# A change to a kernel

A Trainium2 kernel in Tile for eight cores. Each change is traced through the code before it is run; then its result is given, and at the end why.

## The reference

~~~python
import jax, jax.numpy as jnp
from jax import lax
import numpy as np
D_MODEL = 2048
BATCH = 1
SEQ = 1024
DEPTH = 1
D_MIX = D_MODEL
RWKV_W = D_MIX // 2
HGRN_W = D_MIX - RWKV_W
RWKV_HEAD = 64
RWKV_HEADS = RWKV_W // RWKV_HEAD
HGRN_EXPAND = 128
HGRN_HEADS = HGRN_W // HGRN_EXPAND
HGRN_DV = HGRN_W // HGRN_HEADS
DECAY_LORA = 96
A_LORA = 96
CHUNK = 64
NORM_EPS = 1e-6
LNX_EPS = 64e-5
N_RWKV_COLS = 4 * RWKV_W + DECAY_LORA + A_LORA
N_HGRN_COLS = 4 * HGRN_W
N_IN = N_RWKV_COLS + N_HGRN_COLS
kernel_name = "hymba_rwkv7_hgrn2_layer"
def rmsnorm(x, g, eps=NORM_EPS):
    xf = x.astype(jnp.float32)
    y = xf * lax.rsqrt(jnp.mean(xf * xf, axis=-1, keepdims=True) + eps)
    return (y * g.astype(jnp.float32)).astype(x.dtype)
def token_shift(p):
    return jnp.pad(p[:, :-1], ((0, 0), (1, 0), (0, 0)))
def rwkv7_mix(pr, mu, w0, w2, a0, a2, k_k, k_a, r_k, lnx_w, lnx_b):
    B, T, _ = pr.shape
    H, N = RWKV_HEADS, RWKV_HEAD
    pm = pr + mu * (token_shift(pr) - pr)
    idx = np.cumsum([RWKV_W, RWKV_W, RWKV_W, RWKV_W, DECAY_LORA])
    r, k, v, gate, wd, ad = jnp.split(pm, idx, axis=-1)
    w_log = -jax.nn.softplus(-(w0 + jnp.tanh(wd) @ w2)) - 0.5
    decay = jnp.exp(-jnp.exp(w_log))
    a = jax.nn.sigmoid(a0 + ad @ a2)
    kk = (k * k_k).reshape(B, T, H, N)
    kk = kk / jnp.maximum(jnp.linalg.norm(kk, axis=-1, keepdims=True), 1e-12)
    k = k * (1.0 + (a - 1.0) * k_a)
    hs = lambda z: z.reshape(B, T, H, N)
    r4, k4, v4, d4, a4 = hs(r), hs(k), hs(v), hs(decay), hs(a)
    avec = -kk
    bvec = kk * a4
    def step(S, inp):
        rt, wt, kt, vt, at, bt = inp
        Sa = jnp.einsum('bhvk,bhk->bhv', S, at)
        S = S * wt[:, :, None, :] + Sa[..., None] * bt[:, :, None, :] + vt[..., None] * kt[:, :, None, :]
        y = jnp.einsum('bhvk,bhk->bhv', S, rt)
        return S, y
    tm = lambda z: jnp.transpose(z, (1, 0, 2, 3))
    S0 = jnp.zeros((B, H, N, N), jnp.float32)
    _, y = lax.scan(step, S0, (tm(r4), tm(d4), tm(k4), tm(v4), tm(avec), tm(bvec)))
    y = jnp.transpose(y, (1, 0, 2, 3))
    mean = jnp.mean(y, axis=-1, keepdims=True)
    var = jnp.mean(jnp.square(y - mean), axis=-1, keepdims=True)
    y = (y - mean) * lax.rsqrt(var + LNX_EPS)
    y = y.reshape(B, T, RWKV_W) * lnx_w + lnx_b
    bonus = jnp.sum(r4 * k4 * r_k, axis=-1, keepdims=True) * v4
    y = y + bonus.reshape(B, T, RWKV_W)
    return y * jax.nn.silu(gate)
def hgrn2_mix(ph, lb, norm_g):
    B, T, _ = ph.shape
    H, DK, DV, C = HGRN_HEADS, HGRN_EXPAND, HGRN_DV, CHUNK
    nC = T // C
    q, f_raw, i, gate = jnp.split(ph, 4, axis=-1)
    f = lb + (1.0 - lb) * jax.nn.sigmoid(f_raw)
    k = 1.0 - f
    logf = jnp.log(f)
    def chunked(z, d):
        return jnp.transpose(z.reshape(B, nC, C, H, d), (1, 0, 3, 2, 4))
    qc, kc, vc = chunked(q, DK), chunked(k, DK), chunked(i, DV)
    Gc = jnp.cumsum(chunked(logf, DK), axis=-2)
    causal = (jnp.arange(C)[:, None] >= jnp.arange(C)[None, :])[None, None, :, :, None]
    def step(S, inp):
        qt, kt, vt, Gt = inp
        G_last = Gt[:, :, -1, :]
        inter = jnp.einsum('bhtk,bhkv->bhtv', qt * jnp.exp(Gt), S)
        Dlt = Gt[:, :, :, None, :] - Gt[:, :, None, :, :]
        E = jnp.where(causal, jnp.exp(jnp.where(causal, Dlt, 0.0)), 0.0)
        A = jnp.einsum('bhtk,bhsk,bhtsk->bhts', qt, kt, E)
        intra = jnp.einsum('bhts,bhsv->bhtv', A, vt)
        kdec = kt * jnp.exp(G_last[:, :, None, :] - Gt)
        S = S * jnp.exp(G_last)[..., None] + jnp.einsum('bhsk,bhsv->bhkv', kdec, vt)
        return S, inter + intra
    S0 = jnp.zeros((B, H, DK, DV), jnp.float32)
    _, o = lax.scan(step, S0, (qc, kc, vc, Gc))
    o = jnp.transpose(o, (1, 0, 3, 2, 4)).reshape(B, T, H, DV)
    o = o * lax.rsqrt(jnp.mean(o * o, axis=-1, keepdims=True) + NORM_EPS)
    o = o.reshape(B, T, HGRN_W) * norm_g
    return o * jax.nn.silu(gate)
def setup_float32(seed: int = 0) -> dict:
    key = jax.random.key(0)
    ks = jax.random.split(key, 20)
    f32 = jnp.float32
    nrm = lambda k, s, sc: (jax.random.normal(k, s, f32) * sc)
    return {
        "x": nrm(ks[0], (BATCH, SEQ, D_MODEL), 1.0),
        "norm_g": 1.0 + nrm(ks[1], (DEPTH, D_MODEL), 0.02),
        "w_in": nrm(ks[2], (DEPTH, D_MODEL, N_IN), D_MODEL ** -0.5),
        "mu": jax.random.uniform(ks[3], (DEPTH, N_RWKV_COLS), f32, 0.0, 1.0),
        "w0": jax.random.uniform(ks[4], (DEPTH, RWKV_W), f32, -4.0, 0.0),
        "w2": nrm(ks[5], (DEPTH, DECAY_LORA, RWKV_W), 0.1),
        "a0": nrm(ks[6], (DEPTH, RWKV_W), 0.1),
        "a2": nrm(ks[7], (DEPTH, A_LORA, RWKV_W), 0.1),
        "k_k": 0.85 + nrm(ks[8], (DEPTH, RWKV_W), 0.02),
        "k_a": 1.0 + nrm(ks[9], (DEPTH, RWKV_W), 0.02),
        "r_k": nrm(ks[10], (DEPTH, RWKV_HEADS, RWKV_HEAD), 0.1),
        "lnx_w": 1.0 + nrm(ks[11], (DEPTH, RWKV_W), 0.02),
        "lnx_b": nrm(ks[12], (DEPTH, RWKV_W), 0.01),
        "hgrn_norm_g": 1.0 + nrm(ks[13], (DEPTH, HGRN_W), 0.02),
        "lb_param": nrm(ks[14], (DEPTH + 1, HGRN_W), 0.1),
        "w_out": nrm(ks[15], (DEPTH, D_MIX, D_MODEL), D_MIX ** -0.5),
        "final_g": 1.0 + nrm(ks[16], (D_MODEL,), 0.02),
    }
def reference_float32(x, norm_g, w_in, mu, w0, w2, a0, a2, k_k, k_a, r_k, lnx_w, lnx_b,
              hgrn_norm_g, lb_param, w_out, final_g):
    f32 = jnp.float32
    lbs = jnp.cumsum(jax.nn.softmax(lb_param.astype(f32), axis=0), axis=0)
    h = x
    for l in range(DEPTH):
        hn = rmsnorm(h, norm_g[l])
        p = (hn @ w_in[l]).astype(f32)
        pr, ph = p[..., :N_RWKV_COLS], p[..., N_RWKV_COLS:]
        y_r = rwkv7_mix(pr, mu[l].astype(f32), w0[l].astype(f32), w2[l].astype(f32),
                        a0[l].astype(f32), a2[l].astype(f32), k_k[l].astype(f32),
                        k_a[l].astype(f32), r_k[l].astype(f32), lnx_w[l].astype(f32),
                        lnx_b[l].astype(f32))
        y_h = hgrn2_mix(ph, lbs[l], hgrn_norm_g[l].astype(f32))
        y = jnp.concatenate([y_r, y_h], axis=-1).astype(h.dtype)
        h = h + y @ w_out[l]
    return rmsnorm(h, final_g)
_first_inputs = setup_float32
def setup_float32(seed=0):
    import zlib
    import numpy as np
    out = dict(_first_inputs(seed))
    spreads = {}
    factors = {'a0': 4.554,
     'k_k': 8.0,
     'k_a': 8.0,
     'lnx_w': 8.0,
     'lnx_b': 8.0,
     'hgrn_norm_g': 7.459,
     'final_g': 2.899}
    for name, (base, spread) in spreads.items():
        noise = np.random.default_rng([zlib.crc32(name.encode()), seed]).standard_normal(out[name].shape)
        drawn = base * np.exp(spread * noise) if base else spread * noise
        out[name] = __import__('jax').numpy.asarray(drawn.astype(out[name].dtype))
    for name, factor in factors.items():
        out[name] = (out[name] * factor).astype(out[name].dtype)
    return out
_narrow_inputs = setup_float32
def setup_float32(seed=0):
    out = dict(_narrow_inputs(seed))
    wider = {'k_k': 11.39,
     'k_a': 3.76,
     'lnx_w': 5.09,
     'lnx_b': 10.34,
     'hgrn_norm_g': 4.25,
     'final_g': 3.26}
    for name, times in wider.items():
        mean = out[name].mean()
        out[name] = (mean + times * (out[name] - mean)).astype(out[name].dtype)
    return out
_drawn_inputs = setup_float32
def setup_float32(seed=0):
    import zlib
    import numpy as np
    out = dict(_drawn_inputs(seed))
    spreads = {}
    factors = {}
    for name, (base, spread) in spreads.items():
        noise = np.random.default_rng([zlib.crc32(name.encode()), seed]).standard_normal(out[name].shape)
        drawn = base * np.exp(spread * noise) if base else spread * noise
        out[name] = __import__('jax').numpy.asarray(drawn.astype(out[name].dtype))
    for name, factor in factors.items():
        out[name] = (out[name] * factor).astype(out[name].dtype)
    return out
def setup_inputs():
    return {k: jnp.asarray(v).astype(jnp.bfloat16) for k, v in setup_float32(0).items()}
def reference(**inputs):
    out = reference_float32(**{k: v.astype(jnp.float32) for k, v in inputs.items()})
    return jax.tree.map(lambda v: v.astype(jnp.bfloat16), out)
~~~

## The kernel

This version passes the check below. Parts that the changes do not touch are left out, as marked.

~~~python
from contextlib import ExitStack
from concourse import mybir
import concourse.bass as bass
from concourse.kernels.custom_comms.mesh import (
    tile_mesh_allgather_device,
    tile_mesh_alltoall_device,
)
F32 = mybir.dt.float32
BF = mybir.dt.bfloat16
AF = mybir.ActivationFunctionType
OP = mybir.AluOpType
RG = [list(range(8))]
ALL = ("core_a", "core_b", "hbm")
RK_COLS = 4096 + 192
NORM_EPS = 1e-6
LNX_EPS = 64e-5
C_W = 0.6065306597126334
def input_shard_spec():
    return {
        "w0": (None, ALL),
        "w2": (None, None, ALL),
        "a0": (None, ALL),
# ... lines 23 to 33 left out
def kernel(tc, ins, outs):
    nc = tc.nc
    V, A, G, T, S = nc.vector, nc.scalar, nc.gpsimd, nc.tensor, nc.sync
    pid = nc.partition_id()
    x, w_in, out = ins["x"], ins["w_in"], outs[0]
    NS = mybir.DependencyInfo(mybir.DependencyClass.NoSync, mybir.DependencyReason.SCHED_ONLY)
    SY = mybir.DependencyInfo(mybir.DependencyClass.Sync, mybir.DependencyReason.DATA)
    with ExitStack() as es:
        cp = es.enter_context(tc.sbuf_pool(name="const", bufs=1))
        pp = es.enter_context(tc.psum_pool(name="psum", bufs=1))
        def C(shape, dt, name):
            return cp.tile(shape, dt, name=name)
        def H(shape, dt, name, bufs=1, tag=None):
            return hp.tile(shape, dt, name=name, tag=tag or name, bufs=bufs)
        def P(shape, dt, name, tag):
            return pp.tile(shape, dt, name=name, tag=tag, bufs=2)
        yr0 = C([128, 8192], BF, "yr0")
        wo = C([128, 16, 256], BF, "wo")
        xres = C([128, 8, 256], BF, "xres")
        fg = C([128, 256], BF, "fg")
        def flat(t):
            return t[:].rearrange("p a b -> p (a b)")
# ... lines 56 to 65 left out
        def load_w(j):
            base = j * 1024 if j < 4 else RK_COLS + (j - 4) * 1024
            return S.dma_start(out=ws[j][:], in_=w_v[:, :, bass.ds(pid * 128 + base, 128)])
# ... lines 69 to 83 left out
        a2s = C([96, 128], BF, "a2s")
        def sel(ap, pattern, base, cm, op=OP.is_ge, fill=0.0):
            return G.affine_select(ap, ap, pattern, op, fill, base=base, channel_multiplier=cm)
        def grp(ap, g, lo, hi):
            ng = 128 // g
            n = ap.shape[1] // ng
            sel(ap, [[-g, ng], [0, n]], -lo, 1)
            return sel(ap, [[g, ng], [0, n]], hi - 1, -1)
# ... lines 92 to 103 left out
        for d_, s_ in ploads[6:] + [(w2s[:], ins["w2"][0]), (a2s[:], ins["a2"][0])]:
            ld = A.dma_start(out=d_, in_=s_)
            tc.add_manual_dep(ld.ins, sq_i.ins.name, NS, reason="the norm goes first")
# ... lines 107 to 136 left out
        hna_t = [cp.tile([128, 8256], BF, name=f"hna{h}") for h in range(2)]
        hna0 = hna_t[0][:, 0:8192].rearrange("p (g r k j) -> p g r k j", g=2, r=8, k=16)
        hna1 = hna_t[1][:, 0:8192].rearrange("p (r k j) -> p r k j", r=8, k=16)
        def gather(dst, src, stream):
            tile_mesh_allgather_device(tc, dst, src, "R P F -> S P R F", replica_groups=RG, stream=stream)
        def full(name, v, dt=BF):
            t = C([128, 128], dt, name)
            G.memset(t[:], v)
            return t
# ... lines 146 to 151 left out
        LEVELS = (2, 4, 8, 16, 32, 64)
# ... lines 153 to 185 left out
        for ty in range(2):
# ... lines 187 to 195 left out
        tc.add_manual_dep(ld.ins, lor_i.ins.name, SY, reason="the gathers go first")
# ... lines 197 to 199 left out
        for ty in range(2):
            V.memset(lraw[ty][:, 0:1], 0.0)
        def lora_unpack(h):
            for ty in range(2):
                o = lraw[ty][:, 1 + 512 * h : 513 + 512 * h]
                if h == 0:
                    c = V.tensor_copy(
                        o.rearrange("p (g r j) -> p g r j", g=2, r=8),
                        lora[0:96, :, ty, 0:64].rearrange("p r (g j) -> p g r j", g=2),
                    )
                else:
                    c = V.tensor_copy(o.rearrange("p (r j) -> p r j", j=64), lora[0:96, :, ty, 64:128])
            return c
        lora_first = lora_unpack(0)
        for j in (2, 5, 4):
            ld = load_w(j)
            tc.add_manual_dep(ld.ins, lora_first.ins.name, SY, reason="the gathers go first")
        hn1_go = G.tensor_copy(hn1[0:1, 0, 0:1], hn1[0:1, 0, 0:1])
        tc.add_manual_dep(hn1_go.ins, ld.ins.name, SY, reason="after the sections needed before it")
# ... lines 219 to 221 left out
        for j in (6, 3, 7):
            ld = load_w(j)
            tc.add_manual_dep(ld.ins, hn1_in.ins.name, SY, reason="the gathers go first")
        m_h = {}
        for m in (8, 4):
            m_h[m] = C([128, 128], BF, f"m_h{m}")
            ms = G.memset(m_h[m][:], 0.0)
            if m == 8:
                tc.add_manual_dep(ms.ins, lora_first.ins.name, SY, reason="the gathers go first")
            else:
                tc.add_manual_dep(ms.ins, mask_i.ins.name, NS, reason="in order")
            G.memset(m_h[m][:].rearrange("p (g j) -> p g j", j=2 * m)[:, :, m : 2 * m], 1.0)
            mask_i = grp(m_h[m][:], 2 * m, 0, m)
        m_d4 = C([128, 128], BF, "m_d4")
        ms = G.memset(m_d4[:], 1.0)
        tc.add_manual_dep(ms.ins, mask_i.ins.name, NS, reason="in order")
# ... lines 238 to 252 left out
        def pc(i):
            return par[:, i : i + 1]
        def dc(i):
            return der[:, i : i + 1]
# ... lines 257 to 259 left out
        for h in range(2):
# ... lines 261 to 263 left out
            for ty in range(2):
                cur = lraw[ty][:, 1 + 512 * h : 513 + 512 * h]
                d = yr0[0:96, 6144 + 1024 * ty + 512 * h : 6144 + 1024 * ty + 512 * h + 512]
                V.tensor_tensor(d, lraw[ty][:, 512 * h : 512 + 512 * h], cur, OP.subtract)
                dve_i = V.scalar_tensor_tensor(d, d, par[0:96, 4 + ty : 5 + ty], cur, OP.mult, OP.add)
                lmix.append(d)
            phase_a.append(A.activation(lmix[0], lmix[0], AF.Tanh))
            pw = P([128, 512], F32, "pw", "hg")
            T.matmul(pw[:], lhsT=w2s[:], rhs=lmix[0], start=True, stop=True)
            V.memset(lw_h[h][:, :, 0:1], 0.0)
            lwv = lw_h[h][:, :, 1:129]
            phase_a.append(A.activation(lwv, pw[:].rearrange("p (b t) -> p b t", b=4), AF.Tanh, scale=0.5, bias=dc(4)))
            lw_aff.append(V.tensor_scalar(lwv, lwv, 0.5, 0.5, OP.mult, OP.add))
            pa = P([128, 512], F32, "pa", "hg")
            T.matmul(pa[:], lhsT=a2s[:], rhs=lmix[1], start=True, stop=True)
            phase_a.append(A.activation(ta_h[h][:], pa[:], AF.Tanh, scale=0.5, bias=dc(5)))
        for i_ in lw_aff:
            tc.add_manual_dep(i_.ins, dve_i.ins.name, NS, reason="lora first")
        pre6 = A.preload_act_table_set("natural_log_exp_and_others")
        for a_ in phase_a:
            tc.add_manual_dep(pre6.ins, a_.ins.name, NS, reason="act table order")
        def act(*a, **k):
            i_ = A.activation(*a, **k)
            if a[2] in (AF.Exp, AF.Ln):
                tc.add_manual_dep(i_.ins, pre6.ins.name, NS, reason="act table order")
            return i_
        hp = es.enter_context(tc.sbuf_pool(name="half", bufs=1, reuse_waits="tile"))
        late = [
            (wo[:], ins["w_out"][0].rearrange("(k p) c -> p k c", p=128)),
            (xres[:], x[0].rearrange("(n t) d -> t n d", t=128)[:, :, bass.ds(pid * 256, 256)]),
            (fg[:], ins["final_g"][:].unsqueeze(0).to_broadcast([128, 256])),
        ]
        for d_, s_ in late:
            ld = S.dma_start(out=d_, in_=s_)
            tc.add_manual_dep(ld.ins, hn1_in.ins.name, SY, reason="the gathers go first")
        carry = C([128, 4], BF, "carry")
        hs_f = C([128, 128], F32, "hs_f")
        V.memset(hs_f[:], 0.0)
        state = {}
        st0 = C([128, 128], BF, "st0")
        V.memset(st0[:], 0.0)
        state["r"] = st0
        def v4(ap):
            return ap.rearrange("p (b t) -> p b t", b=4)
        def proj(h, j):
            ps = P([128, 512], F32, "proj", "proj")
            if h == 0 and j == 1:
                for g in range(2):
                    for k in range(16):
                        mm_i = T.matmul(
                            ps[:, 256 * g : 256 * g + 256], lhsT=ws[j][:, k, :], rhs=hna0[:, g, :, k, :], start=k == 0, stop=k == 15
                        )
                    if g == 0:
                        tc.add_manual_dep(ppar_i.ins, mm_i.ins.name, NS, reason="the projection goes first")
                return ps
            for k in range(16):
                rhs = hna1[:, :, k, :] if h else hna0[:, :, :, k, :].rearrange("p g r j -> p (g r) j")
                T.matmul(ps[:], lhsT=ws[j][:, k, :], rhs=rhs, start=k == 0, stop=k == 15)
            return ps
        def mixed(h, j):
            ps = proj(h, j)
            mp = H([128, 513], BF, "mp", 2)
            first = h == 0
            if h == 0:
                V.memset(mp[:, 0:1], 0.0)
            else:
                V.tensor_copy(mp[:, 0:1], carry[:, j : j + 1])
            cp_i = act(mp[:, 1:513], ps[:], AF.Copy, scale=pc(j))
            if first and j != 1:
                tc.add_manual_dep(cp_i.ins, phase_a[-1].ins.name, NS, reason="lora first")
            if h == 0:
                cy_i = V.tensor_copy(carry[:, j : j + 1], mp[:, 512:513])
                if first:
                    tc.add_manual_dep(cy_i.ins, dve_i.ins.name, NS, reason="lora first")
            o = H([128, 512], BF, f"mx{j}")
            st_i = V.scalar_tensor_tensor(o[:], ps[:], dc(j), mp[:, 0:512], OP.mult, OP.add)
            if first:
                tc.add_manual_dep(st_i.ins, dve_i.ins.name, NS, reason="lora first")
            return o
        def sigm(o, z):
            e_ = H([128, 512], F32, "sg", 2)
            zc = H([128, 512], BF, "tmp", 2)
            V.tensor_scalar(zc[:], z[:], -40.0, None, OP.max)
            act(e_[:], zc[:], AF.Exp, scale=-1.0)
            act(e_[:], e_[:], AF.Ln, bias=1.0)
            act(o[:], e_[:], AF.Exp, scale=-1.0)
        def tokmajor(src, dst, tag):
            pt = P([128, 4, 128], BF, "ptk", tag)
            for b in range(4):
                T.transpose(pt[:, b, :], src[:, 128 * b : 128 * b + 128], ident[:])
            act(dst, pt[:], AF.Copy)
        def rwkv(h):
            R = {}
            lw, ta = lw_h[h], ta_h[h]
            gc = H([128, 4, 129], F32, "gc")
            V.tensor_tensor_scan(
                gc[:].rearrange("p b t -> p (b t)"), scm1[:].rearrange("p b t -> p (b t)"),
                lw[:].rearrange("p b t -> p (b t)"), 0.0, OP.mult, OP.add,
            )
            wr = H([128, 3, 4], F32, "wr", 2)
            act(wr[:, 0, :], gc[:, :, 64], AF.Exp, scale=-C_W)
            gd = lw
            V.tensor_tensor(gd[:], gc[:], gc[:, :, 64:65].to_broadcast([128, 4, 129]), OP.subtract)
            act(wr[:, 1, :], gd[:, :, 128], AF.Exp, scale=-C_W)
            V.tensor_tensor(wr[:, 2, 0:3], wr[:, 1, 0:3], wr[:, 0, 1:4], OP.mult)
# ... lines 369 to 380 left out
            pn = P([128, 512], F32, "pn", "rg")
            T.matmul(pn[:], lhsT=bd1[:], rhs=ksq[:], start=True, stop=True)
            nn = H([128, 512], F32, "fr")
            V.tensor_scalar(nn[:], pn[:], 1e-24, 1.4e14, OP.max, OP.min)
# ... lines 385 to 392 left out
            aneg = H([128, 512], BF, "tmp", 2)
            V.tensor_scalar(aneg[:], ta[:], -0.5, -0.5, OP.mult, OP.add)
            V.tensor_tensor(bet[:], kkn[:], aneg[:], OP.mult)
            V.tensor_tensor(bet[:], bet[:], e_n[:], OP.mult)
            k2 = H([128, 512], BF, "k2")
            V.tensor_scalar(k2[:], ta[:], dc(6), dc(7), OP.mult, OP.add)
            V.tensor_tensor(k2[:], k2[:], kx[:], OP.mult)
            kh = H([128, 512], BF, "kh")
# ... lines 401 to 407 left out
            def amat(l, r, hd, dst, pool):
                ps = P([128, 4, 128], F32, "pam", "rg")
                for b in range(4):
                    T.matmul(
                        ps[:, b, :],
                        lhsT=l[64 * hd : 64 * hd + 64, 128 * b : 128 * b + 128],
                        rhs=r[64 * hd : 64 * hd + 64, 128 * b : 128 * b + 128],
                        start=True, stop=True,
                    )
                if pool:
                    act(dst, ps[:], AF.Copy)
                    G.affine_select(dst, dst, [[0, 4], [1, 128]], OP.is_ge, 0.0, base=0, channel_multiplier=-1)
                else:
                    V.tensor_tensor(dst, ps[:], m_lt[:].unsqueeze(1).to_broadcast([128, 4, 128]), OP.mult)
            lt = H([128, 8, 128], BF, "lt")
            tm = H([128, 8, 128], BF, "tm")
# ... lines 424 to 426 left out
            rkm = H([128, 8, 128], BF, "rkm")
            def hs(t, hd):
                return t[:, 4 * hd : 4 * hd + 4, :]
            for hd in range(2):
                amat(bet, alp, hd, hs(lt, hd), False)
            V.tensor_tensor(lt[:], lt[:], identb.to_broadcast([128, 8, 128]), OP.add)
            V.tensor_tensor(tt[:], lt[:], m_tt1[:].unsqueeze(1).to_broadcast([128, 8, 128]), OP.mult)
            ptm = P([128, 8, 128], BF, "ptm", "inv")
            for i in range(8):
                T.transpose(ptm[:, i, :], tt[:, i, :], ident[:])
            act(tm[:], ptm[:], AF.Copy)
            for m in LEVELS:
                def hc(ap, q):
                    if len(ap.shape) == 3:
                        return ap.rearrange("p i (g q m) -> p i g q m", q=2, m=m)[:, :, :, q, :]
                    return ap.rearrange("p (g q m) -> p g q m", q=2, m=m)[:, :, q, :]
                def pgm(ap):
                    return ap.rearrange("p i (g m) -> p i g m", m=m)
                p1 = p1b[m]
                pq = P([128, 8, 64], F32, "pq", "inv")
                for i in range(8):
                    T.matmul(pq[:, i, :], lhsT=lt[:, i, :], rhs=hc(tm[:, i, :], 0), start=True, stop=True)
                V.tensor_tensor(
                    hc(p1[:], 0), pgm(pq[:]),
                    m_p[m][:].rearrange("p (g m) -> p g m", m=m).unsqueeze(1).to_broadcast([128, 8, 64 // m, m]), OP.mult,
                )
                if m < 64:
                    pt2 = P([128, 8, 64], F32, "pt2", "inv")
                    for i in range(8):
                        T.matmul(pt2[:, i, :], lhsT=tt[:, i, :], rhs=hc(p1[:, i, :], 0), start=True, stop=True)
                pqt = P([128, 8, 64], F32, "pqt", "inv")
                for i in range(8):
                    T.matmul(pqt[:, i, :], lhsT=p1[:, i, :], rhs=hc(tt[:, i, :], 1), start=True, stop=True)
                if m < 64:
                    act(hc(tm[:], 0), pgm(pt2[:]), AF.Copy)
                act(hc(tt[:], 1), pgm(pqt[:]), AF.Copy)
            vx = mixed(h, 2)
            xa = H([128, 4, 2, 128], BF, "xa")
            tokmajor(alp, xa[:, :, 1, :], "rg")
            bt_t = H([128, 4, 128], BF, "bt_t")
            tokmajor(bet, bt_t[:], "rg")
            kh_t = H([128, 4, 128], BF, "kh_t")
            tokmajor(kh, kh_t[:], "rg")
            vx_t = H([128, 4, 128], BF, "vx_t")
            tokmajor(vx, vx_t[:], "rg")
            for hd in range(2):
                amat(kh, alp, hd, hs(ak, hd), False)
                amat(bet, rh, hd, hs(rb, hd), True)
                amat(kh, rh, hd, hs(rkm, hd), True)
            pbn = P([128, 512], F32, "pbn", "rg")
            T.matmul(pbn[:], lhsT=bd1[:], rhs=rk[:], start=True, stop=True)
            bon = H([128, 512], BF, "bon", 1, "kkr")
            V.tensor_tensor(bon[:], pbn[:], vx[:], OP.mult)
            px = P([128, 4, 128], F32, "px", "rg")
            for b in range(4):
                for hd in range(2):
                    sl = slice(64 * hd, 64 * hd + 64)
                    T.matmul(px[:, b, sl], lhsT=ak[:, 4 * hd + b, :], rhs=vx_t[:, b, sl], start=True, stop=True)
            act(xa[:, :, 0, :], px[:], AF.Copy)
            ua = H([128, 4, 2, 128], BF, "ua", 1, "tm")
            for bb in range(2):
                pu = P([128, 2, 2, 128], F32, "pu", "inv")
                for b2 in range(2):
                    for hd in range(2):
                        b, sl = 2 * bb + b2, slice(64 * hd, 64 * hd + 64)
                        T.matmul(pu[:, b2, :, sl], lhsT=tt[:, 4 * hd + b, :], rhs=xa[:, b, :, sl], start=True, stop=True)
                act(ua[:, 2 * bb : 2 * bb + 2], pu[:], AF.Copy)
            pm = P([128, 4, 128], F32, "pm", "inv")
            pnn = P([128, 4, 128], F32, "pnn", "inv")
            for b in range(4):
                T.matmul(pm[:, b, :], lhsT=ua[:, b, 1, :], rhs=bt_t[:, b, :], start=True, stop=True)
            for b in range(4):
                T.matmul(pnn[:, b, :], lhsT=bt_t[:, b, :], rhs=ua[:, b, 0, :], start=True, stop=False)
                T.matmul(pnn[:, b, :], lhsT=kh_t[:, b, :], rhs=vx_t[:, b, :], start=False, stop=True)
            for hd in range(2):
                sl = slice(64 * hd, 64 * hd + 64)
                V.tensor_tensor(mbd[sl, :, sl], pm[sl, :, sl], ident[sl, sl].unsqueeze(1).to_broadcast([64, 4, 64]), OP.add)
                V.tensor_tensor(nbd[sl, :, sl], pnn[sl, :, sl], wr[sl, 2, :].unsqueeze(2).to_broadcast([64, 4, 64]), OP.mult)
            pr = P([128, 4, 128], F32, "pr", "rg")
            for b in range(4):
                for hd in range(2):
                    sl = slice(64 * hd, 64 * hd + 64)
                    T.matmul(pr[sl, b, :], lhsT=ua[:, b, 1, sl], rhs=rb[:, 4 * hd + b, :], start=True, stop=True)
            rt = H([128, 4, 128], BF, "rt", 1, "e_c")
            V.tensor_tensor(rt[:], pr[:], v4(rh[:]), OP.add)
            py = P([128, 4, 128], F32, "py", "rg")
            for b in range(4):
                for hd in range(2):
                    sl = slice(64 * hd, 64 * hd + 64)
                    T.matmul(py[sl, b, :], lhsT=ua[:, b, 0, sl], rhs=rb[:, 4 * hd + b, :], start=b == 0, stop=False, skip_group_check=True)
                    T.matmul(py[sl, b, :], lhsT=vx_t[:, b, sl], rhs=rkm[:, 4 * hd + b, :], start=False, stop=False, skip_group_check=True)
            st = state["r"]
            if h == 1:
# ... lines 520 to 522 left out
            for b in range(4):
                if not (h == 1 and b == 3):
                    pst = P([128, 128], F32, "pst", "inv")
                    T.matmul(pst[:], lhsT=mbd[:, b, :], rhs=st[:], start=True, stop=True)
                    stn = H([128, 128], BF, "st", 6)
                    V.scalar_tensor_tensor(stn[:], pst[:], wr[:, 2, b : b + 1], nbd[:, b, :], OP.mult, OP.add)
                T.matmul(py[:, b, :], lhsT=st[:], rhs=rt[:, b, :], start=False, stop=b == 3, skip_group_check=True)
                st = stn
            state["r"] = st
            yb = H([128, 512], BF, "yb", 2, "tmp")
            act(yb[:], py[:].rearrange("p b t -> p (b t)"), AF.Copy)
            pc_ = P([128, 512], F32, "pc_", "rg")
            T.matmul(pc_[:], lhsT=cen[:], rhs=yb[:], start=True, stop=True)
            ysq = H([128, 512], BF, "tmp", 2)
            act(ysq[:], pc_[:], AF.Square)
            pv = P([128, 512], F32, "pv", "rg")
            T.matmul(pv[:], lhsT=bd64[:], rhs=ysq[:], start=True, stop=True)
            rv = H([128, 512], F32, "fr")
            act(rv[:], pv[:], AF.Ln, bias=cb[:, 1:2])
            act(rv[:], rv[:], AF.Exp, scale=-0.5)
            yn = H([128, 512], BF, "yn", 2)
            V.tensor_tensor(yn[:], pc_[:], rv[:], OP.mult)
            V.tensor_scalar(yn[:], yn[:], pc(11), pc(12), OP.mult, OP.add)
            V.tensor_tensor(yn[:], yn[:], bon[:], OP.add)
            R["yn"] = yn
            return R
        def gate_r(h):
            gx = mixed(h, 3)
            gs = H([128, 512], BF, "gs", 1, "e_n")
            sigm(gs, gx)
            V.tensor_tensor(gs[:], gs[:], gx[:], OP.mult)
            return gs
        def gate_h(h):
            pg = proj(h, 7)
            hg = H([128, 512], BF, "hgt", 1, "hq")
            act(hg[:], pg[:], AF.Copy)
            gh = H([128, 512], BF, "gh", 1, "e_p")
            sigm(gh, hg)
            V.tensor_tensor(gh[:], gh[:], hg[:], OP.mult)
            return gh
        def hgrn(h, hook=None):
            pf = proj(h, 5)
            fe = H([128, 512], F32, "fe")
            act(fe[:], pf[:], AF.Relu, bias=cb[:, 3:4])
            act(fe[:], fe[:], AF.Exp, scale=-1.0, bias=cb[:, 3:4])
            fs_ = H([128, 512], F32, "f32b")
            act(fs_[:], fe[:], AF.Ln, bias=1.0)
            act(fs_[:], fs_[:], AF.Exp, scale=-1.0)
            hk = H([128, 512], BF, "hk")
            V.scalar_tensor_tensor(hk[:], fe[:], dc(13), fs_[:], OP.mult, OP.mult)
            act(fs_[:], fs_[:], AF.Ln, scale=dc(13), bias=dc(14))
            gg = H([128, 512], F32, "gg")
            V.tensor_tensor_scan(gg[:], scm2[:].rearrange("p b t -> p (b t)"), fs_[:], 0.0, OP.mult, OP.add)
            g4 = v4(gg[:])
            kd = H([128, 512], BF, "kd")
            for b in range(4):
                act(kd[:, 128 * b : 128 * b + 128], gg[:, 128 * b : 128 * b + 128], AF.Exp, scale=-1.0, bias=gg[:, 128 * b + 127 : 128 * b + 128])
            V.tensor_tensor(kd[:], kd[:], hk[:], OP.mult)
            kd_t = H([128, 4, 128], BF, "kd_t")
            tokmajor(kd, kd_t[:], "hg")
            egc = H([128, 4], F32, "egc")
            act(egc[:], g4[:, :, 127], AF.Exp)
            pqr = proj(h, 4)
            hq = H([128, 512], BF, "hq")
            act(hq[:], pqr[:], AF.Copy)
            q0 = H([128, 512], BF, "q0")
            act(q0[:], gg[:], AF.Exp)
            V.tensor_tensor(q0[:], q0[:], hq[:], OP.mult)
            pa1 = P([128, 4, 128], F32, "pa1", "hg")
            T.matmul(pa1[:], lhsT=zer[:], rhs=hq[:], start=True, stop=False, skip_group_check=True)
            hm = []
            for m in (64, 32, 16, 8, 4):
                ng = 512 // (2 * m)
                def sp(t, q):
                    return t[:].rearrange("p (g q m) -> p g q m", q=2, m=m)[:, :, q, :]
                dd = H([128, 512], F32, "dd", 2)
                gvw = gg[:].rearrange("p (g w) -> p g w", w=2 * m)
                G.tensor_tensor(
                    dd[:].rearrange("p (g w) -> p g w", w=2 * m), gvw, gvw[:, :, m - 1 : m].to_broadcast([128, ng, 2 * m]), OP.subtract
                )
                ee = H([128, 512], BF, "ee", 3)
                act(sp(ee, 0), sp(dd, 0), AF.Exp, scale=-1.0)
                act(sp(ee, 1), sp(dd, 1), AF.Exp)
                V.tensor_tensor(sp(ee, 0), sp(ee, 0), sp(hk, 0), OP.mult)
                V.tensor_tensor(sp(ee, 1), sp(ee, 1), sp(hq, 1), OP.mult)
                if m >= 16:
                    for b in range(4):
                        for g in range(64 // m):
                            o = 2 * m * g
                            T.matmul(
                                pa1[o : o + m, b, o + m : o + 2 * m],
                                lhsT=ee[:, 128 * b + o : 128 * b + o + m],
                                rhs=ee[:, 128 * b + o + m : 128 * b + o + 2 * m],
                                start=False, stop=(m == 16 and b == 3 and g == 3), skip_group_check=True,
                            )
                    if m == 16:
                        am1 = H([128, 4, 128], BF, "am1")
                        act(am1[:], pa1[:], AF.Copy)
                        hm.append(am1)
                else:
                    pl_ = P([128, 4, 128], F32, "plv", "hg")
                    for b in range(4):
                        eb = ee[:, 128 * b : 128 * b + 128]
                        T.matmul(pl_[:, b, :], lhsT=eb, rhs=eb, start=True, stop=True)
                    am = H([128, 4, 128], BF, f"am{m}")
                    V.tensor_tensor(am[:], pl_[:], m_h[m][:].unsqueeze(1).to_broadcast([128, 4, 128]), OP.mult)
                    hm.append(am)
            d4 = H([128, 512], F32, "dd", 2)
            gv4 = gg[:].rearrange("p (g w) -> p g w", w=4)
            G.tensor_tensor(d4[:].rearrange("p (g w) -> p g w", w=4), gv4, gv4[:, :, 1:2].to_broadcast([128, 128, 4]), OP.subtract)
            qd = H([128, 512], BF, "ee", 3)
            kdd = H([128, 512], BF, "ee", 3)
            act(qd[:], d4[:], AF.Exp)
            act(kdd[:], d4[:], AF.Exp, scale=-1.0)
            V.tensor_tensor(qd[:], qd[:], hq[:], OP.mult)
            V.tensor_tensor(kdd[:], kdd[:], hk[:], OP.mult)
            pd = P([128, 4, 128], F32, "plv", "hg")
            for b in range(4):
                sl = slice(128 * b, 128 * b + 128)
                T.matmul(pd[:, b, :], lhsT=kdd[:, sl], rhs=qd[:, sl], start=True, stop=True)
            amd = H([128, 4, 128], BF, "amd")
            V.tensor_tensor(amd[:], pd[:], m_d4[:].unsqueeze(1).to_broadcast([128, 4, 128]), OP.mult)
            hm.append(amd)
            if hook:
                hook()
            pi = proj(h, 6)
            hv = H([128, 512], BF, "hv")
            act(hv[:], pi[:], AF.Copy)
            hv_t = H([128, 4, 128], BF, "hv_t")
            tokmajor(hv, hv_t[:], "hg")
            pks = P([128, 4, 128], F32, "pks", "hg")
            for b in range(4):
                T.matmul(pks[:, b, :], lhsT=kd_t[:, b, :], rhs=hv_t[:, b, :], start=True, stop=True)
            po = P([128, 4, 128], F32, "po", "hg")
            for b in range(4):
                for i, a_ in enumerate(hm):
                    T.matmul(po[:, b, :], lhsT=hv_t[:, b, :], rhs=a_[:, b, :], start=i == 0, stop=False)
                hsb = H([128, 128], BF, "hsb", 2)
                act(hsb[:], hs_f[:], AF.Copy)
                T.matmul(po[:, b, :], lhsT=hsb[:], rhs=q0[:, 128 * b : 128 * b + 128], start=False, stop=True)
                V.scalar_tensor_tensor(hs_f[:], hs_f[:], egc[:, b : b + 1], pks[:, b, :], OP.mult, OP.add)
            osq = H([128, 512], BF, "osq", 3, "ee")
            act(osq[:], po[:].rearrange("p b t -> p (b t)"), AF.Square)
            pms = P([128, 512], F32, "pms", "hg")
            T.matmul(pms[:], lhsT=on128[:], rhs=osq[:], start=True, stop=True)
            rm = H([128, 512], F32, "fe")
            act(rm[:], pms[:], AF.Ln, bias=cb[:, 2:3])
            act(rm[:], rm[:], AF.Exp, scale=-0.5)
            on = H([128, 512], BF, "on", 2)
            V.scalar_tensor_tensor(on[:], po[:].rearrange("p b t -> p (b t)"), pc(13), rm[:], OP.mult, OP.mult)
            return on
        ysb = [[C([128, 512], BF, f"ysb{h}{ty}") for ty in range(2)] for h in range(2)]
        yrt = {}
        for ty in range(2):
            yrt[0, ty, 0] = yr0[:, 4096 * ty : 4096 * ty + 4096].rearrange("p (r t) -> p r t", r=8)
        for (ty, u), j in (((0, 0), 1), ((0, 1), 0), ((1, 0), 2), ((1, 1), 5)):
            yrt[1, ty, u] = flat(ws[j]).rearrange("p (r t) -> p r t", r=8)
        def exchange(h, ty, y, g):
            V.tensor_tensor(ysb[h][ty][:], y[:], g[:], OP.mult)
            if h == 0:
                gather(yrt[0, ty, 0], ysb[h][ty][:], ty)
            else:
                for u in range(2):
                    gather(yrt[1, ty, u], ysb[h][ty][:, 256 * u : 256 * u + 256], 4 + 2 * ty + u)
        oas = {}
        last = {}
        def after(eng, i_):
            if eng in last:
                tc.add_manual_dep(i_.ins, last[eng].ins.name, NS, reason="order of the output stage")
            last[eng] = i_
        def outproj(n):
            ob = H([128, 258], BF, "ob", 2)
            pj = P([128, 512], F32, "proj", "proj")
            for k in range(16):
                ty = k // 8
                if n < 4:
                    l_ = yrt[0, ty, 0][:, k % 8, 128 * n : 128 * n + 128]
                else:
                    l_ = yrt[1, ty, (n - 4) // 2][:, k % 8, 128 * (n % 2) : 128 * (n % 2) + 128]
                T.matmul(pj[:, 0:256], lhsT=l_, rhs=wo[:, k, :], start=k == 0, stop=k == 15)
            hs = H([128, 256], F32, "hs", 2)
            after("v", V.tensor_tensor(hs[:], pj[:, 0:256], xres[:, n, :], OP.add))
            hsq = H([128, 256], BF, "hsq", 2)
            after("a", act(hsq[:], hs[:], AF.Square, accum_out=ob[:, 256:258].bitcast(F32)))
            after("v", V.tensor_tensor(ob[:, 0:256], hs[:], fg[:], OP.mult))
            oa = hna_t[n // 4][:, 2064 * (n % 4) : 2064 * (n % 4) + 2064].rearrange("p (r c) -> p r c", r=8)
            gather(oa.bitcast(F32), ob[:].bitcast(F32), (2, 3, 0, 1)[n % 4])
            oas[n] = oa
        def write(n):
            oa = oas[n]
            sr = H([128, 2], F32, "sr", 2)
            after("v", V.reduce_sum(sr[:, 0:1], oa[:, :, 256:258].bitcast(F32).rearrange("p r o -> p (r o)"), axis=mybir.AxisListType.X))
            after("a", act(sr[:, 1:2], sr[:, 0:1], AF.Ln, scale=1.0 / 2048, bias=cb[:, 2:3]))
            after("a", act(sr[:, 1:2], sr[:, 1:2], AF.Exp, scale=-0.5))
            ov = oa[:, :, 0:256]
            after("v", V.tensor_scalar(ov, ov, sr[:, 1:2], None, OP.mult))
            S.dma_start(out=out[0, 128 * n : 128 * n + 128, :].rearrange("t (r c) -> t r c", r=8), in_=ov)
        def first_half_out():
            for n in range(4):
                outproj(n)
        R0 = rwkv(0)
        o0 = hgrn(0)
        exchange(0, 0, R0["yn"], gate_r(0))
        exchange(0, 1, o0, gate_h(0))
        R1 = rwkv(1)
        o1 = hgrn(1, first_half_out)
        write(0)
        write(1)
        exchange(1, 0, R1["yn"], gate_r(1))
        write(2)
        write(3)
        exchange(1, 1, o1, gate_h(1))
        outproj(4)
        outproj(5)
        outproj(6)
        write(4)
        outproj(7)
        write(5)
        write(6)
        write(7)
~~~

## The check

Each version is built for the chip and then run in the instruction-level simulator with its race detector on. The run must end, and the outputs must be finite and agree with the reference within bounds. A version can fail by a data race, a semaphore race, a deadlock, NaN or inf, wrong values, a read of memory that it has not written, or a refusal by the build. The simulator fills memory that was never written with NaN and refuses most reads of bytes that still belong to an earlier tile. Tile gives a tile its slot at its first write; tiles of one tag take their slots in the order in which the code first writes them, while other ready work may be reordered; a deadlock over slots is found when the kernel is built.

## Change 1, to the kernel above

~~~diff
--- before.py
+++ after.py
@@ -550,16 +550,16 @@
             gx = mixed(h, 3)
             gs = H([128, 512], BF, "gs", 1, "e_n")
             sigm(gs, gx)
-            V.tensor_tensor(gs[:], gs[:], gx[:], OP.mult)
-            return gs
+            return gx, gs
         def gate_h(h):
             pg = proj(h, 7)
             hg = H([128, 512], BF, "hgt", 1, "hq")
             act(hg[:], pg[:], AF.Copy)
             gh = H([128, 512], BF, "gh", 1, "e_p")
             sigm(gh, hg)
-            V.tensor_tensor(gh[:], gh[:], hg[:], OP.mult)
-            return gh
+            return hg, gh
+        def fill(am, mask, ps):
+            V.copy_predicated(am[:], mask[:].bitcast(mybir.dt.uint16).unsqueeze(1).to_broadcast([128, 4, 128]), ps[:])
         def hgrn(h, hook=None):
             pf = proj(h, 5)
             fe = H([128, 512], F32, "fe")
@@ -582,6 +582,20 @@
             tokmajor(kd, kd_t[:], "hg")
             egc = H([128, 4], F32, "egc")
             act(egc[:], g4[:, :, 127], AF.Exp)
+            pi = proj(h, 6)
+            hv = H([128, 512], BF, "hv")
+            act(hv[:], pi[:], AF.Copy)
+            hv_t = H([128, 4, 128], BF, "hv_t")
+            tokmajor(hv, hv_t[:], "hg")
+            pks = P([128, 4, 128], F32, "pks", "hg")
+            for b in range(4):
+                T.matmul(pks[:, b, :], lhsT=kd_t[:, b, :], rhs=hv_t[:, b, :], start=True, stop=True)
+            hsb = H([128, 4, 128], BF, "hsb")
+            V.tensor_copy(hsb[:, 0, :], hs_f[:])
+            for b in range(4):
+                if b < 3:
+                    V.scalar_tensor_tensor(hsb[:, b + 1, :], hs_f[:], egc[:, b : b + 1], pks[:, b, :], OP.mult, OP.add)
+                V.scalar_tensor_tensor(hs_f[:], hs_f[:], egc[:, b : b + 1], pks[:, b, :], OP.mult, OP.add)
             pqr = proj(h, 4)
             hq = H([128, 512], BF, "hq")
             act(hq[:], pqr[:], AF.Copy)
@@ -590,7 +604,6 @@
             V.tensor_tensor(q0[:], q0[:], hq[:], OP.mult)
             pa1 = P([128, 4, 128], F32, "pa1", "hg")
             T.matmul(pa1[:], lhsT=zer[:], rhs=hq[:], start=True, stop=False, skip_group_check=True)
-            hm = []
             for m in (64, 32, 16, 8, 4):
                 ng = 512 // (2 * m)
                 def sp(t, q):
@@ -616,17 +629,14 @@
                                 start=False, stop=(m == 16 and b == 3 and g == 3), skip_group_check=True,
                             )
                     if m == 16:
-                        am1 = H([128, 4, 128], BF, "am1")
-                        act(am1[:], pa1[:], AF.Copy)
-                        hm.append(am1)
+                        am = H([128, 4, 128], BF, "am")
+                        act(am[:], pa1[:], AF.Copy)
                 else:
                     pl_ = P([128, 4, 128], F32, "plv", "hg")
                     for b in range(4):
                         eb = ee[:, 128 * b : 128 * b + 128]
                         T.matmul(pl_[:, b, :], lhsT=eb, rhs=eb, start=True, stop=True)
-                    am = H([128, 4, 128], BF, f"am{m}")
-                    V.tensor_tensor(am[:], pl_[:], m_h[m][:].unsqueeze(1).to_broadcast([128, 4, 128]), OP.mult)
-                    hm.append(am)
+                    fill(am, m_h[m], pl_)
             d4 = H([128, 512], F32, "dd", 2)
             gv4 = gg[:].rearrange("p (g w) -> p g w", w=4)
             G.tensor_tensor(d4[:].rearrange("p (g w) -> p g w", w=4), gv4, gv4[:, :, 1:2].to_broadcast([128, 128, 4]), OP.subtract)
@@ -640,27 +650,13 @@
             for b in range(4):
                 sl = slice(128 * b, 128 * b + 128)
                 T.matmul(pd[:, b, :], lhsT=kdd[:, sl], rhs=qd[:, sl], start=True, stop=True)
-            amd = H([128, 4, 128], BF, "amd")
-            V.tensor_tensor(amd[:], pd[:], m_d4[:].unsqueeze(1).to_broadcast([128, 4, 128]), OP.mult)
-            hm.append(amd)
+            fill(am, m_d4, pd)
             if hook:
                 hook()
-            pi = proj(h, 6)
-            hv = H([128, 512], BF, "hv")
-            act(hv[:], pi[:], AF.Copy)
-            hv_t = H([128, 4, 128], BF, "hv_t")
-            tokmajor(hv, hv_t[:], "hg")
-            pks = P([128, 4, 128], F32, "pks", "hg")
-            for b in range(4):
-                T.matmul(pks[:, b, :], lhsT=kd_t[:, b, :], rhs=hv_t[:, b, :], start=True, stop=True)
             po = P([128, 4, 128], F32, "po", "hg")
             for b in range(4):
-                for i, a_ in enumerate(hm):
-                    T.matmul(po[:, b, :], lhsT=hv_t[:, b, :], rhs=a_[:, b, :], start=i == 0, stop=False)
-                hsb = H([128, 128], BF, "hsb", 2)
-                act(hsb[:], hs_f[:], AF.Copy)
-                T.matmul(po[:, b, :], lhsT=hsb[:], rhs=q0[:, 128 * b : 128 * b + 128], start=False, stop=True)
-                V.scalar_tensor_tensor(hs_f[:], hs_f[:], egc[:, b : b + 1], pks[:, b, :], OP.mult, OP.add)
+                T.matmul(po[:, b, :], lhsT=hsb[:, b, :], rhs=q0[:, 128 * b : 128 * b + 128], start=True, stop=False)
+                T.matmul(po[:, b, :], lhsT=hv_t[:, b, :], rhs=am[:, b, :], start=False, stop=True)
             osq = H([128, 512], BF, "osq", 3, "ee")
             act(osq[:], po[:].rearrange("p b t -> p (b t)"), AF.Square)
             pms = P([128, 512], F32, "pms", "hg")
@@ -678,7 +674,8 @@
         for (ty, u), j in (((0, 0), 1), ((0, 1), 0), ((1, 0), 2), ((1, 1), 5)):
             yrt[1, ty, u] = flat(ws[j]).rearrange("p (r t) -> p r t", r=8)
         def exchange(h, ty, y, g):
-            V.tensor_tensor(ysb[h][ty][:], y[:], g[:], OP.mult)
+            V.tensor_tensor(y[:], y[:], g[0][:], OP.mult)
+            V.tensor_tensor(ysb[h][ty][:], y[:], g[1][:], OP.mult)
             if h == 0:
                 gather(yrt[0, ty, 0], ysb[h][ty][:], ty)
             else:
@@ -690,18 +687,28 @@
             if eng in last:
                 tc.add_manual_dep(i_.ins, last[eng].ins.name, NS, reason="order of the output stage")
             last[eng] = i_
-        def outproj(n):
-            ob = H([128, 258], BF, "ob", 2)
-            pj = P([128, 512], F32, "proj", "proj")
-            for k in range(16):
-                ty = k // 8
+        def part(n, ps, ty):
+            for k in range(8 * ty, 8 * ty + 8):
                 if n < 4:
                     l_ = yrt[0, ty, 0][:, k % 8, 128 * n : 128 * n + 128]
                 else:
                     l_ = yrt[1, ty, (n - 4) // 2][:, k % 8, 128 * (n % 2) : 128 * (n % 2) + 128]
-                T.matmul(pj[:, 0:256], lhsT=l_, rhs=wo[:, k, :], start=k == 0, stop=k == 15)
+                T.matmul(ps, lhsT=l_, rhs=wo[:, k, :], start=k == 0, stop=k == 15, skip_group_check=True)
+        opp = {}
+        def first_type(n):
+            pj = P([128, 512], F32, "proj", "proj")
+            for u in range(2):
+                opp[n + u] = pj[:, 256 * u : 256 * u + 256]
+                part(n + u, opp[n + u], 0)
+        def outproj(n):
+            ob = H([128, 258], BF, "ob", 4)
+            if n < 4:
+                opp[n] = P([128, 512], F32, "proj", "proj")[:, 0:256]
+                part(n, opp[n], 0)
+            part(n, opp[n], 1)
+            pj = opp[n]
             hs = H([128, 256], F32, "hs", 2)
-            after("v", V.tensor_tensor(hs[:], pj[:, 0:256], xres[:, n, :], OP.add))
+            after("v", V.tensor_tensor(hs[:], pj, xres[:, n, :], OP.add))
             hsq = H([128, 256], BF, "hsq", 2)
             after("a", act(hsq[:], hs[:], AF.Square, accum_out=ob[:, 256:258].bitcast(F32)))
             after("v", V.tensor_tensor(ob[:, 0:256], hs[:], fg[:], OP.mult))
@@ -717,22 +724,25 @@
             ov = oa[:, :, 0:256]
             after("v", V.tensor_scalar(ov, ov, sr[:, 1:2], None, OP.mult))
             S.dma_start(out=out[0, 128 * n : 128 * n + 128, :].rearrange("t (r c) -> t r c", r=8), in_=ov)
-        def first_half_out():
-            for n in range(4):
-                outproj(n)
         R0 = rwkv(0)
         o0 = hgrn(0)
         exchange(0, 0, R0["yn"], gate_r(0))
         exchange(0, 1, o0, gate_h(0))
         R1 = rwkv(1)
-        o1 = hgrn(1, first_half_out)
+        o1 = hgrn(1)
+        outproj(0)
+        outproj(1)
+        exchange(1, 0, R1["yn"], gate_r(1))
         write(0)
+        exchange(1, 1, o1, gate_h(1))
         write(1)
-        exchange(1, 0, R1["yn"], gate_r(1))
+        outproj(2)
+        outproj(3)
+        first_type(4)
+        first_type(6)
         write(2)
+        outproj(4)
         write(3)
-        exchange(1, 1, o1, gate_h(1))
-        outproj(4)
         outproj(5)
         outproj(6)
         write(4)
~~~

### Trace

1. The hunks in order.
- `gate_r` and `gate_h` return the pair (input, sigmoid); tags `mx3`, `e_n`, `hq`, `e_p`.
- New `fill`: a predicated VectorE copy from a PSUM tile into a bf16 tile, with a bf16 mask bitcast to uint16.
- `hgrn`: the `proj(h, 6)`, `hv`, `hv_t`, `pks` block moves ahead of `proj(h, 4)`. `hsb` becomes one [128, 4, 128] tile holding four states.
- `hgrn`: `am1`, `am8`, `am4` and `amd` merge into one `am`; `po` gets two matmuls per block instead of five.
- `exchange` does two multiplies, the first in place on `y`.
- `part`, `first_type` and a new `outproj`: tag `proj`, with two 256-column sums in one [128, 512] fp32 tile; `ob` goes to 4 buffers.
- The tail is reordered; the hook is no longer passed.

2. Gates. Does `y * gx * gs` still mean y times silu? The old code formed `gs*gx` first, and only bf16 rounding moves. `gx` (tag `mx3`, one buffer) must live until `exchange`. Its next first write is `mixed(1, 3)` in `gate_r(1)`, after `exchange(0, 0, ...)`. `hg` in tag `hq` is next replaced by `hq` of `hgrn(1)`, after `exchange(0, 1, ...)`. `R["yn"]` and `on` are not read after `exchange`. This holds.

3. `fill`. The mask holds 1.0 (0x3F80, nonzero as uint16) or 0.0 (0x0000). Of the data operands only `ps` lies in PSUM; `am` and the mask are in SBUF, so the one-PSUM-input limit holds. Is replacing equal to adding? `pa1` starts as zeros from `zer` and gets only the cross blocks of m = 64, 32, 16. The m = 8 and m = 4 masks select cross blocks inside smaller groups, and `m_d4` (its last lines are left out) is used for the groups of 4. These sets are disjoint, so the copied entries were zero before. `am` is written whole by `act(am[:], pa1[:], AF.Copy)` at m = 16, before the fills at m = 8 and 4. The dtype mix of the predicated copy is not settled by the Trainium skill, and nothing printed contradicts it.

4. The moved state block. `pks` needs `kd_t` and `hv_t`, both written above it. At b = 0, `hsb[:, 0]` copies `hs_f`, `hsb[:, 1]` takes `hs_f*egc0 + pks0`, and `hs_f` then takes the same value. At b = 2, `hsb[:, 3]` is made; at b = 3 only `hs_f` advances. So block b reads the state before b, as in the old loop. Each `V` instruction reads the old `hs_f` before the in-place update; Tile supplies the waits. For half 1, `hs_f` carries over.

5. Slots of tag `hg` (2): `ptk` for `kd`, `ptk` for `hv`, `pks`, `pa1`, `plv`, `plv`, `plv`, `po`, `pms`. `pks` is drained by the state block, which needs no later `hg` tile. `pa1` is held up to m = 16, while nothing else of the tag is first written in that span; the first `plv` comes after `am`. No cycle arises. `proj` takes `pf`, `pi`, `pqr`, each drained by a copy or Relu.

6. `po`. Per b the first matmul has `start=True` and the second `start=False`, and the group closes before b + 1 begins. A `start` at b + 1 clears bits of the bank but no data, and block b is never accumulated again. Correct.

7. SBUF: three 1 KiB `am` tiles go, `hsb` gains 512 bytes and `ob` two buffers of 516 bytes. The sum shrinks.

8. `first_type(4)`. It takes one tile: `pj = P([128, 512], F32, ...)`, 2048 bytes per partition, exactly one bank. `opp[4] = pj[:, 0:256]` and `opp[5] = pj[:, 256:512]`. By hand:
- u = 0: `part(4, opp[4], 0)`, k = 0 with `start=k == 0` true, then k = 1..7 with start false. Columns 0..255 hold the ty 0 sum, bits set.
- u = 1: `part(5, opp[5], 0)`, k = 0 has `start=True` again, in the same bank and all four quadrants.
The PSUM page of the Trainium skill states that such a first matmul clears the written bits of the whole 2 KiB bank on the quadrants written, whatever columns it covers. So columns 0..255 keep their data but lose their bits. Then k = 1..7 accumulate in columns 256..511.

9. Is group 4 closed at that point? No: `outproj(4)` later runs `part(n, opp[n], 1)`, k = 8..15, all with `start` false. At k = 8 the bits of columns 0..255 are clear, so that product overwrites the ty 0 sum; k = 9..15 add to it. `opp[4]` ends as the sum over k = 8..15 only: the RWKV half of `y @ w_out` is lost for tokens 512..639. For n = 5 the bits were set by its own k = 0 and nothing clears them afterwards (k = 8 is not a start), so 5 is right. `first_type(6)` repeats the pattern: 6 loses its half, 7 is right.

10. Could reordering rescue it? Both parts write one tile on TensorE, and that page has matmuls complete in program order. Running part 5's start before part 4's would merely move the damage to 5. Could the simulator clear only the written columns? The existing `py` code uses `start=b == 0` only and relies on b = 1..3 finding their bits clear from that one start, so a whole-bank clear is what the check exercises. `skip_group_check=True` on the matmul silences the group check.

11. Remaining places. For n < 4 each `outproj` has its own tile with one start, so those are sound. `proj` slots: `first_type(4)` and `first_type(6)` hold both, and no new `proj` tile is first written afterwards, so no deadlock. `exchange(1, 0)` gathers into `ws[1]` and `ws[0]`, last read in `rwkv(1)`; `exchange(1, 1)` uses `ws[2]` and `ws[5]`, last read in `rwkv(1)` and `hgrn(1)`. `hna_t[1]` is overwritten from `outproj(4)` on, after `proj(1, 7)`. Streams: 2, 3, then 4 to 7, then 0, 1, then 2, 3, 0, 1; each repeats in the earlier relative order. The `after` chains follow code order, and each `write(n)` follows its `outproj(n)`.

12. Weighing. The missing ty 0 half in token blocks 4 and 6 is certain on every schedule that keeps the code order, is finite, and is large: half of the contraction for 256 of 1024 tokens. The statistic for the final norm is also taken from the wrong sum. The only competing risk is a build refusal of the predicated copy's dtypes, which nothing printed supports. The forecast is wrong values.

Verdict before the run: it gives wrong values (chance of passing: 4 in 100).

### Result

The version gave wrong values.

~~~text
AssertionError: relative error 3.424926e-01 > 2e-2
assert 0.34249259897090856 < 0.02
~~~

## Trying a fix

Steps 8 and 9 hold: relative error 3.424926e-01 against the bound 2e-2 fits the `ty` 0 sums lost for n = 4 and 6. The odd parts' `start=k == 0` in `part` must go; columns 256 to 511 already have clear bits from the even start, as in `py`.

~~~diff
--- before.py
+++ after.py
@@ -694,5 +694,5 @@
                 else:
                     l_ = yrt[1, ty, (n - 4) // 2][:, k % 8, 128 * (n % 2) : 128 * (n % 2) + 128]
-                T.matmul(ps, lhsT=l_, rhs=wo[:, k, :], start=k == 0, stop=k == 15, skip_group_check=True)
+                T.matmul(ps, lhsT=l_, rhs=wo[:, k, :], start=k == 0 and (n < 4 or n % 2 == 0), stop=k == 15, skip_group_check=True)
         opp = {}
         def first_type(n):
~~~

Each shared bank gets one start, from n = 4 or 6. The first matmul of n = 5 or 7 finds clear bits and overwrites; everything later adds. For n < 4 nothing changes. The new risk is order: the odd part now needs the even start to come first. Both read the same `yrt[1, 0, u]`, and code order should decide. No space or slot count changes. A smaller hidden error remains possible, but a pass is expected. Chance of passing: 91 in 100.

The patched version passed the check.

The run confirms that with one start per shared bank the outputs agree with the reference within bounds; the patched version was not run on a chip. The patch cures the fault: the product of k = 8 for n = 4 and 6 now adds to the sum over k = 0..7. It adds no dependency and gives up no part of the change. It does rely on the even start being issued before the odd part. The code writes them in that order, and for these two TensorE writes to one bank of one tile Tile keeps nothing beyond queue order.

## Why change 1 failed

The rule that decides is the one on the PSUM page of the Trainium skill: a starting matmul clears the written bits, not the data, of the whole bank on the quadrants that it writes, and a later matmul without the start flag overwrites where the bit is clear. Before the change each `outproj` had its own `proj` tile and ran its 16 matmuls as one group.

On a chip. The same page reports this overwrite as measured, with no error raised.

The trace in hindsight. Steps 8 and 9 decided it, and they hold: the second start in the bank, then k = 8 overwriting columns 0..255. Step 5 lists the `hg` tiles of `hgrn`; the tag also serves `pw` and `pa` before it, which the list omits, and its conclusion stands. Step 3 rested partly on left-out lines for `m_d4` and left the dtypes of the predicated copy open; the patched version keeps `fill` unchanged, so the build and the simulator accept it. The pass shows no second fault that the check can see.

To carry over. When a change opens a second accumulation group in a PSUM bank and quadrant while the first is still open, check that no matmul with the start flag is issued there before the first group is complete. Check also that the second group uses other columns, and that these have clear bits or hold zeros before its first matmul.
